# A change to a kernel

A Trainium2 kernel in raw Bass. Each change is traced through the code before it is run; then its result is given, and at the end why.

## The inputs

From the reference program:

~~~python
D_MODEL = 1024
BATCH = 1
SEQ = 256
DEPTH = 2
ROPE_THETA = 10000.0
EPS = 1e-6
LN_EPS = 1e-5
MLA_H = 8
MLA_NOPE = 64
MLA_ROPE = 32
MLA_V = 64
Q_LORA = 256
KV_LORA = 128
ATTN_BLOCK = 128
GDN_H = 4
GDN_DK = 128
GDN_DV = 128
CONV_W = 4
GDN_CHUNK = 64
ML_H = 4
ML_DK = 64
ML_DV = 128
ML_CHUNK = 64
SWA_H = 8
SWA_KV = 2
SWA_D = 64
WINDOW = 128
N_EXPERTS = 64
N_GROUPS = 8
TOPK_GROUPS = 4
TOP_K = 8
D_EXPERT = 256
D_SHARED = 256
ROUTED_SCALE = 2.5
DISPATCH_BLOCK = 128
DN_ALPHA = (2 * DEPTH) ** 0.25
DN_BETA = (8 * DEPTH) ** -0.25
EV_SIZES = (Q_LORA, KV_LORA + MLA_ROPE, GDN_H * GDN_DK, GDN_H * GDN_DK, GDN_H * GDN_DV, GDN_H, GDN_H, GDN_H * GDN_DV)
OD_SIZES = (ML_H * ML_DK, ML_H * ML_DK, ML_H * ML_DV, ML_H, ML_H, ML_H * ML_DV, SWA_H * SWA_D, SWA_KV * SWA_D, SWA_KV * SWA_D)
EV_IN = sum(EV_SIZES)
OD_IN = sum(OD_SIZES)
EV_MIX = MLA_H * MLA_V + GDN_H * GDN_DV
OD_MIX = ML_H * ML_DV + SWA_H * SWA_D
kernel_name = "hybrid_mla_gdn_mlstm_swa_moe_deepnorm"
~~~

The reference program's inputs, by name, type and shape:

~~~text
x: float32 [1, 256, 1024]
positions: int32 [1, 256]
ev_w_in: float32 [1, 1024, 2472]
mla_q_norm: float32 [1, 256]
mla_w_qb: float32 [1, 256, 768]
mla_kv_norm: float32 [1, 128]
mla_w_kvb: float32 [1, 128, 1024]
gdn_conv: float32 [1, 4, 1536]
gdn_a_log: float32 [1, 4]
gdn_dt_bias: float32 [1, 4]
gdn_norm: float32 [1, 128]
ev_w_out: float32 [1, 1024, 1024]
od_w_in: float32 [1, 1024, 2312]
mlstm_b_i: float32 [1, 4]
mlstm_b_f: float32 [1, 4]
mlstm_norm: float32 [1, 512]
swa_sinks: float32 [1, 8]
od_w_out: float32 [1, 1024, 1024]
ln1_g: float32 [2, 1024]
ln1_b: float32 [2, 1024]
router_w: float32 [2, 1024, 64]
router_b: float32 [2, 64]
moe_w_gate: float32 [2, 64, 1024, 256]
moe_w_up: float32 [2, 64, 1024, 256]
moe_w_down: float32 [2, 64, 256, 1024]
shared_w_gate: float32 [2, 1024, 256]
shared_w_up: float32 [2, 1024, 256]
shared_w_down: float32 [2, 256, 1024]
ln2_g: float32 [2, 1024]
ln2_b: float32 [2, 1024]
~~~

## The kernel

This version passes the check below. Parts that the changes do not touch are left out, as marked.

~~~python
from contextlib import ExitStack
import numpy as np
import concourse.bass as bass
from concourse import mybir
F32 = mybir.dt.float32
BF16 = mybir.dt.bfloat16
F32R = mybir.dt.float32r
I32 = mybir.dt.int32
ALU = mybir.AluOpType
ACT = mybir.ActivationFunctionType
AX = mybir.AxisListType
P = 128
D = 1024
S = 256
NT = S // P
KD = D // P
BANK = 512
N_EXP = 64
# ... lines 19 to 22 left out
FE = 256
KF = FE // P
CAPACITY = 32
SLOTS = NT * CAPACITY
PAIRS = N_EXP // 2
MAX_OVER = 64
RESID_OFFSET = 221120
SHARED_OFFSET = 204736
# ... lines 31 to 38 left out
NEG = -1e30
# ... lines 40 to 46 left out
LH, LK, LV = 4, 64, 128
# ... lines 48 to 85 left out
def persistent(ctx, nc):
    def sb(name, shape, dt=F32):
        return ctx.enter_context(nc.sbuf_tensor(name, shape, dt))
    k = named()
    k.x = sb("x_tokens", [P, NT, D])
# ... lines 91 to 93 left out
    k.w_down_both = sb("w_down_ring", [P, 4, KF, D])
    k.w_down = [k.w_down_both[:, i] for i in range(4)]
    k.ln = sb("ln_gain_bias", [P, 2, D])
# ... lines 97 to 106 left out
    k.router_b = sb("router_b_sb", [P, N_EXP])
    k.gate_bias = sb("mlstm_gate_bias", [LH, 2])
    k.ident = sb("identity", [P, P])
    k.ident_bf = sb("identity_bf", [P, P], BF16)
    k.ones = sb("ones", [P, P])
# ... lines 112 to 125 stand in the diff
    nc.vector.memset(k.ones_bf[:], 1.0)
    nc.vector.memset(k.no_later[:], 0.0)
# ... lines 128 to 134 stand in the diff
def constants_gpsimd(nc, k, s, pool):
    step = Chain(pool, s.constants)
    step(nc.gpsimd.iota(k.slot_no[:], [[1, CAPACITY]], base=1, channel_multiplier=0,
                        allow_small_or_imprecise_dtypes=True))
    step(nc.gpsimd.iota(k.pass_no[:], [[1, 1]], base=0, channel_multiplier=1,
                        allow_small_or_imprecise_dtypes=True))
    pool.wait_ge(s.zeros, 1)
    step(nc.gpsimd.affine_select(out=k.ident[:], in_=k.ident[:], pattern=[[-1, P]],
                                 compare_op=ALU.not_equal, fill=1.0, base=0, channel_multiplier=1))
    step(nc.gpsimd.tensor_copy(k.ident_bf[:], k.ident[:]))
    step(nc.gpsimd.affine_select(out=k.before_bf[:], in_=k.ones_bf[:], pattern=[[1, P]],
                                 compare_op=ALU.is_gt, fill=0.0, base=0, channel_multiplier=-1))
    step(nc.gpsimd.affine_select(out=k.earlier8[:], in_=k.earlier8[:], pattern=[[1, GROUPS], [-1, GROUPS]],
                                 compare_op=ALU.is_gt, fill=0.0, base=0, channel_multiplier=0))
    step(nc.gpsimd.affine_select(out=k.upto[:], in_=k.ones[:], pattern=[[1, P]],
                                 compare_op=ALU.is_ge, fill=0.0, base=0, channel_multiplier=-1))
    step(nc.gpsimd.affine_select(out=k.no_later[:, P:2 * P], in_=k.no_later[:, P:2 * P], pattern=[[-1, P]],
                                 compare_op=ALU.is_ge, fill=NEG, base=0, channel_multiplier=1))
    step(nc.gpsimd.affine_select(out=k.no_later_T[:], in_=k.no_later_T[:], pattern=[[1, P]],
                                 compare_op=ALU.is_ge, fill=NEG, base=0, channel_multiplier=-1))
    step(nc.gpsimd.affine_select(out=k.off_strict[:], in_=k.off_strict[:], pattern=[[-1, P]],
                                 compare_op=ALU.is_gt, fill=-NEG, base=0, channel_multiplier=1))
    step(nc.gpsimd.affine_select(out=k.block8[:], in_=k.block8[:], pattern=[[-8, P // 8], [0, 8]],
# ... lines 158 to 168 stand in the diff
                                          ALU.mult, ALU.add)
def statistics(nc, dve, step, w, t, half):
    return nc.vector.bn_stats(w.bn[:, t, half, :], w.resid[:, t, half * BANK:(half + 1) * BANK])
def gain_centred(nc, k, w, t, centre, op):
# ... lines 173 to 178 left out
                total=sb("total", [P, 1]), off_mean=sb("off_mean", [P, 1]), squares=sb("squares", [P, 1]))
EXPERT_SEMAPHORES = dict(
    experts="router gu0 gu1 dn0 dn1 dn_extra",
    moe="mixed variance1 root1 normed1 tables shared_w shared_wd xT_psum xT dve x_high parts logits scores selected places "
            "table_sb table_dram "
            "table_back shared_up shared_h shared_silu shared_hT_psum shared_hT "
            "match match_bf quad_gates slot_gates gates_read silu h up gather_a gather_b xsel_a xsel_b turned turned_sb "
            "gates matchT match_turned high_a high_b low_a low_b "
            "down_a down_b combined "
            "y_ready variance root resid1 centred1 act_ln normed stored eps")
def load_up(sp, k, d, layer, slot, pair, which, sem):
    sp.dma_start(k.w_up[slot][:].rearrange("p a k f -> p (a k f)").unsqueeze(1).unsqueeze(1),
                 d.moe_up[layer, bass.ds(pair, 1), :, bass.ds(which, 1)].rearrange("i p j n -> p i j n")).then_inc(sem, 16)
def load_down(sp, place, d, layer, pair, which, sem):
    sp.dma_start(place.rearrange("p j n -> p (j n)").unsqueeze(1).unsqueeze(1),
# ... lines 194 to 207 left out
def output_and_experts(nc, k, d, layer, x, s, border, chunks, mixer, out=None, fetch_next=None):
    end = STAGE_OFFSET
    def at(name, shape, dt, offset):
        return nc.alloc_sbuf_tensor_at(f"moe{layer}_{name}", shape, dt, offset=offset)
    def sb(name, shape, dt=F32):
        nonlocal end
        place, size = end, int(np.prod(shape[1:])) * (2 if dt is BF16 else 4)
        end += -(-size // 32) * 32
        assert end <= SHARED_OFFSET
        return at(name, shape, dt, place)
    w1 = named(**layer_norm_tiles(lambda n, sh: sb(f"mix_{n}", sh), at("mix_resid", [P, NT, D], F32, RESID_OFFSET)))
    w = named(**layer_norm_tiles(sb, at("resid", [P, NT, D], F32, RESID_OFFSET)))
    x_low = at("x_low", [P, NT, KD, P], F32R, RESID_OFFSET)
    x_high = sb("x_high", [P, NT, KD, P], F32R)
    match = sb("match", [P, NT, 8, CAPACITY], F32R)
    match_bf = sb("match_bf", [P, 8, NT, CAPACITY], BF16)
    quad_gates = sb("quad_gates", [P, NT, 8, 3], BF16)
    xsel = sb("x_selected", [P, KD, 8 * SLOTS])
# ... lines 226 to 232 stand in the diff
    slot_gate = sb("slot_gate", [P, 4])
    hT = at("hT", [P, KF * P], F32, end)
    score = sb("score", [P, NT, N_EXP])
    biased = sb("biased", [P, NT, N_EXP])
# ... lines 237 to 262 left out
    back_i = at("back_i", [P, MAX_OVER, 4], I32, SHARED_OFFSET + 15 * D)
    back = at("back", [P, MAX_OVER, 4], F32, SHARED_OFFSET + 13 * D)
    shifted = at("shifted", [P, NT, 2], F32, SHARED_OFFSET + 14 * D)
    extra_down_both = at("w_down_extra", [P, 2, KF, D], F32, SHARED_OFFSET - 2 * 4 * KF * D)
# ... lines 267 to 277 left out
    def pe_up(slots, i, taken=None):
        for kk in range(KD):
            if taken is not None and kk == KD - 2:
                nc.tensor.wait_ge(s.xsel_a, taken)
            if taken is not None and kk == KD - 1:
# ... lines 283 to 288 left out
    def pe_gather(taken, matched):
        pe_wait = nc.tensor.wait_ge
        pe_wait(s.match, matched)
        for kk in range(KD):
            if kk >= 3:
                pe_wait((s.xsel_a, s.xsel_b)[(kk - 3) % 2], taken + (kk - 3) // 2 + 1)
            for t in range(NT):
                cols = slice(t * 8 * CAPACITY, (t + 1) * 8 * CAPACITY)
                for part in (x_high, x_low):
                    last = nc.tensor.matmul(k.psum[:, gather_bank[kk], cols], part[:, t, kk, :],
                                            match[:, t].rearrange("p e s -> p (e s)"), start=part is x_high, stop=part is x_low)
            last.then_inc((s.gather_a, s.gather_b)[kk % 2], 1)
    def pe_gather_two(bank):
        for c in range(4):
            for t in range(NT):
                cols = slice(c * P + t * 2 * CAPACITY, c * P + (t + 1) * 2 * CAPACITY)
                for part in (x_high, x_low):
                    last = nc.tensor.matmul(k.psum[:, bank, cols], part[:, t, 4 * (bank - 4) + c, :],
                                            match[:, t, 0:2, :].rearrange("p e s -> p (e s)"), start=part is x_high,
                                            stop=part is x_low)
# ... lines 309 to 313 left out
    def pe_slot_gates(pairs=4):
        for j in range(pairs):
            for e in range(2):
                for t in range(NT):
                    own = (e * NT + t) * CAPACITY
                    last = nc.tensor.matmul(k.psum[own:own + CAPACITY, 7, 3 * j:3 * j + 3], match_bf[:, 2 * j + e, t, :],
                                            quad_gates[:, t, 2 * j + e, :], start=True, stop=True)
        return last
    def pe_turn(early=False):
        for j in range(KF):
            last = nc.tensor.transpose(k.psum[:, turn_bank(early), j * P:(j + 1) * P], h[:, j * P:(j + 1) * P], k.ident[:])
        return last
    def pe_turn_match(pairs=4):
        for i in range(pairs):
# ... lines 328 to 340 stand in the diff
                last = nc.tensor.matmul(k.psum[e * SLOTS:(e + 1) * SLOTS, bank, :], hT[:, j * P + e * SLOTS:j * P + (e + 1) * SLOTS],
                                        places[e][:, j, half * BANK:(half + 1) * BANK],
                                        start=j == 0, stop=j == KF - 1)
        return last
    def flat(ap):
        return ap.rearrange("p a b -> p (a b)")
    gu, dn = [x.gu0, x.gu1], [x.dn0, x.dn1]
    def sync(sp):
# ... lines 349 to 355 left out
        sp.dma_start(k.mixT[:].rearrange("p k t -> p (k t)"), d.shared_down[layer]).then_inc(s.shared_wd, 16)
        sp.wait_ge(s.normed1, NT)
        for i, src in enumerate((d.ln2_g, d.ln2_b)):
            sp.dma_start(k.ln[:, i, :], src[layer:layer + 1].to_broadcast([P, D])).then_inc(s.tables, 16)
# ... lines 360 to 373 left out
        with sp.Fori(3, PAIRS // 2) as i:
# ... lines 375 to 379 left out
        with sp.If(n_over > 0):
            sp.wait_ge(s.combined, PAIRS)
            with sp.Fori(0, (n_over + 1) // 2) as i:
                experts = [sp.value_load(k.over_dram[bass.ds(2 * i + j, 1), 0:1], min_val=0,
                                         max_val=N_EXP - 1) for j in range(2)]
                sp.wait_ge(s.combined, i + PAIRS + 2)
# ... lines 386 to 388 left out
        if fetch_next is not None:
            fetch_next(sp)
        if out is not None:
# ... lines 392 to 394 left out
            sp.dma_start(out[P:, 0:BANK], k.x[:, 1, 0:BANK]).then_inc(s.stored, 16)
            sp.wait_ge(s.stored, 48)
    def tensor(pe):
# ... lines 398 to 400 left out
        for t in range(NT):
            mixer.mixed_tile(pe, t)
            for half in range(2):
                output_product(nc, k, t, half, chunks, begin=False).then_inc(s.mixed, 1)
        def turn_x(t):
            pe.wait_ge(s.normed1, t + 1)
            for b in range(2):
                for c in range(4):
                    last = nc.tensor.transpose(k.psum[:, 4 + b, c * P:(c + 1) * P], k.x[:, t, 4 * b + c:D:KD], k.ident[:])
# ... lines 410 to 417 left out
        def shared_up(t, rows):
            for kk in rows:
# ... lines 420 to 432 left out
        last = nc.tensor.matmul(k.psum[0:MAX_OVER, 0, 2 * N_EXP:(2 + NT) * N_EXP], k.ones_bf[:, 0:MAX_OVER], chosen,
                                start=True, stop=True)
# ... lines 435 to 442 left out
        def shared_down(t, half):
            for j in range(KF):
                nc.tensor.matmul(k.psum[:, 2 * t + half, :], shT[:, t, j, :], shared_wd[:, j, half * BANK:(half + 1) * BANK],
                                 start=False, stop=True, skip_group_check=True)
        def first_two_pairs():
# ... lines 448 to 453 left out
            pe_turn(early=True).then_inc(s.turned, 1)
# ... lines 455 to 457 left out
            pe_turn_match().then_inc(s.match_turned, 1)
            pe.wait_ge(s.turned_sb, 1)
# ... lines 460 to 464 left out
            for t in range(NT):
                for j in range(KF):
                    last = nc.tensor.transpose(k.psum[:, 6, (t * KF + j) * P:(t * KF + j + 1) * P],
                                               sh[:, t, j * P:(j + 1) * P], k.ident[:])
            last.then_inc(s.shared_hT_psum, 1)
            pe.wait_ge(s.matchT, 1)
            pe.wait_ge(s.low_a, 1)
            pe.wait_ge(s.low_b, 1)
            pe_combine(0, 0, begin=True)
            pe_turn(early=True).then_inc(s.turned, 1)
            pe_combine(0, 1, begin=True).then_inc(s.combined, 1)
            pe.wait_ge(s.turned_sb, 2)
            pe.wait_ge(dn[1], 16)
            pe_down(k.w_down[2:4], 0, 4).then_inc(s.down_a, 1)
            pe_down(k.w_down[2:4], 1, 7).then_inc(s.down_b, 1)
            pe.wait_ge(s.shared_hT, 1)
        def pair(q, i, first=False, final=False):
            p, par = 4 * q + i, i % 2
# ... lines 483 to 489 left out
            pe.wait_ge(s.low_a, p)
            pe.wait_ge(s.low_b, p)
            pe.wait_ge(s.matchT, q + 1 if i else q)
            if i == 3 and not final:
                pe_gather(4 * (q + 1), q + 2)
                pe.wait_ge(s.quad_gates, q + 2)
# ... lines 496 to 508 stand in the diff
            if first and i == 2:
                pe.wait_ge(s.shared_wd, 16)
                shared_down(0, 0)
                shared_down(0, 1)
            pe.wait_ge(s.turned_sb, p + 1)
# ... lines 514 to 531 left out
            pair(QUADS - 1, i, final=True)
        pe.wait_ge(s.table_back, 16)
        n_over = pe.value_load(k.over_dram[0:1, 2:3], min_val=0, max_val=MAX_OVER)
        pair(QUADS - 1, 3, final=True)
        shared_down(1, 0)
# ... lines 537 to 552 stand in the diff
                pe_gather_two(4)
                pe_gather_two(5).then_inc(s.gather_a, 1)
                pe.wait_ge(s.xsel_a, i + 4 * QUADS + 1)
                pe.wait_ge(s.xsel_b, i + 4 * QUADS + 1)
                pe.wait_ge(gu[1], 64 * i + 16 * (PAIRS // 2) + 16 + 64)
                pe_up((2, 3), 0).then_inc(s.up, 1)
                pe.wait_ge(s.h, i + PAIRS + 1)
                pe_turn(early=True)
                pe_turn_match(1).then_inc(s.turned, 1)
                pe.wait_ge(s.turned_sb, 2 * i + PAIRS + 2)
                pe_down(k.w_down[2:4], 0, 4)
# ... lines 564 to 569 stand in the diff
        mixer.scalar(act)
        act.wait_ge(s.eps, 1)
        nc.scalar.activation(w1.early[:], w1.ln_eps[:], ACT.Sqrt)
        def root1(t):
            act.wait_ge(s.variance1, t + 1)
            nc.scalar.activation(w1.root[:, t:t + 1], w1.meanvar[:, t, 1:2], ACT.Sqrt,
                                 bias=w1.ln_eps[:, 0:1]).then_inc(s.root1, 1)
        def take_xT(t):
            for b in range(2):
                act.wait_ge(s.xT_psum, 2 * t + b + 1)
                nc.scalar.copy(k.xT[:, 4 * b:4 * b + 4, t * P:(t + 1) * P],
                               k.psum[:, 4 + b, :].rearrange("p (c n) -> p c n", c=4)).then_inc(s.xT, 1)
        def high_part(t):
            act.wait_ge(s.normed1, t + 1)
            nc.scalar.copy(x_high[:, t], k.x[:, t, :].rearrange("p (c k) -> p k c", k=KD)).then_inc(s.x_high, 1)
# ... lines 585 to 600 left out
        def take_selected(taken):
            for c in range(KD // 2):
                act.wait_ge(s.gather_a, taken + c + 1)
                nc.scalar.copy(filled(2 * c), gathered(2 * c)).then_inc(s.xsel_a, 1)
        take_selected(0)
        def take_silu(p):
            act.wait_ge(s.up, p + 1)
            nc.scalar.activation(silu[:], up_ps[:, 0:FE], ACT.Silu).then_inc(s.silu, 1)
        def take_turned(p, early=False):
            act.wait_ge(s.turned, p + 1)
# ... lines 611 to 620 stand in the diff
            act.wait_ge(s.down_b, p + 1)
            nc.scalar.copy(high[:, BANK:], last_ps).then_inc(s.high_b, 1)
        def pair(q, i, final=False):
            p = 4 * q + i
            take_silu(p)
# ... lines 626 to 655 left out
        with act.If(n_over > 0):
            with act.Fori(0, (n_over + 1) // 2) as i:
                act.wait_ge(s.gather_a, i + 4 * QUADS + 1)
                for to, of in zip(two_filled(0), two_gathered(4)):
                    last = nc.scalar.copy(to, of)
                last.then_inc(s.xsel_a, 1)
                act.wait_ge(s.up, i + PAIRS + 1)
# ... lines 663 to 671 stand in the diff
        if layer == 0:
            act.wait_ge(border.cleared, 1)
        nc.scalar.activation(w.early[:], w.ln_eps[:], ACT.Sqrt)
        last_root(act, 0)
        if out is not None:
# ... lines 677 to 680 left out
            nc.scalar.activation(w.off_mean[:], w.total[:], ACT.Copy, scale=-1.0 / D).then_inc(s.centred1, 1)
# ... lines 682 to 685 left out
            nc.scalar.activation(w.root[:, 1:2], w.squares[:], ACT.Sqrt, scale=1.0 / D, bias=w.ln_eps[:, 0:1]).then_inc(s.root, 1)
            act.wait_ge(s.normed, 3)
            act.dma_start(out[P:, BANK:], k.x[:, 1, BANK:]).then_inc(s.stored, 16)
# ... lines 689 to 691 left out
    def gpsimd(pool):
# ... lines 693 to 695 left out
        pool.wait_ge(s.gates, 1)
# ... lines 697 to 703 left out
    def vector(dve):
# ... lines 705 to 707 left out
        step = Chain(dve, s.dve)
# ... lines 709 to 757 left out
        def match_matrix(q):
            slot = over(over(k.slot_no[:], 1, 8), 1, NT)
            places = over(place[:, :, bass.ds(8 * q, 8)], 3, CAPACITY)
# ... lines 761 to 781 left out
        nc.vector.tensor_copy(gate_parts[:, :, :, 2], gate[:]).then_inc(s.gates, 1)
# ... lines 783 to 786 left out
        step(nc.vector.tensor_scalar(over1[:], count[:], CAPACITY + 0.5, None, ALU.is_gt))
        for n in range(2, P // CAPACITY):
            step(nc.vector.tensor_scalar(over2[:], count[:], n * CAPACITY + 0.5, None, ALU.is_gt))
# ... lines 790 to 799 left out
        step(nc.vector.tensor_scalar(table[:, 1:2], table[:, 1:2], 1.0, float(CAPACITY), ALU.add, ALU.mult))
# ... lines 801 to 810 left out
        def take_low(p):
            dve.wait_ge(s.high_a, p + 1)
            nc.vector.tensor_tensor(low[:, 0:BANK], k.psum[:, 4, :], high[:, 0:BANK], ALU.subtract).then_inc(s.low_a, 1)
            dve.wait_ge(s.high_b, p + 1)
            nc.vector.tensor_tensor(low[:, BANK:], last_ps, high[:, BANK:], ALU.subtract).then_inc(s.low_b, 1)
        def pair(q, i, final=False):
            p = 4 * q + i
            gated_h(q, i)
            if i == 2 and not final:
                dve.wait_ge(s.match_turned, q + 1)
# ... lines 821 to 845 left out
        with dve.If(n_over > 0):
            nc.vector.tensor_copy(back[:], back_i[:]).then_inc(s.gates, 1)
            dve.wait_ge(s.gates, 2)
            dve.wait_ge(s.combined, PAIRS + 1)
            slot = over(k.slot_no[:], 1, NT)
            with dve.Fori(0, (n_over + 1) // 2) as i:
                experts = [dve.value_load(k.over_dram[bass.ds(2 * i + j, 1), 0:1], min_val=0,
                                          max_val=N_EXP - 1) for j in range(2)]
                dve.wait_ge(s.combined, i + PAIRS + 2)
                for j, e in enumerate(experts):
# ... lines 856 to 859 left out
                    nc.vector.tensor_tensor(match_bf[:, j], slot, over(shifted[:, :, j], 2, CAPACITY), ALU.is_equal)
                    nc.vector.tensor_tensor(match[:, :, j, :], slot, over(shifted[:, :, j], 2, CAPACITY),
# ... lines 862 to 870 left out
                dve.wait_ge(s.silu, i + PAIRS + 1)
# ... lines 872 to 874 left out
                dve.wait_ge(s.high_a, 2 * i + PAIRS + 2)
                nc.vector.tensor_tensor(low[:, 0:BANK], k.psum[:, 4, :], high[:, 0:BANK], ALU.subtract).then_inc(s.low_a, 1)
                nc.vector.tensor_tensor(low[:, BANK:], last_ps, high[:, BANK:], ALU.subtract).then_inc(s.low_a, 1)
        dve.wait_ge(s.tables, 32)
        for half in range(2):
            dve.wait_ge(s.y_ready, half + 1)
# ... lines 881 to 884 left out
        def residual1():
            for half in range(2):
                dve.wait_ge(s.y_ready, 2 + half + 1)
                residual(nc, k, w, 1, half).then_inc(s.resid1, 1)
        if out is not None:
# ... lines 890 to 894 left out
        if out is None:
            for half in range(2):
                dve.wait_ge(s.y_ready, 2 + half + 1)
# ... lines 898 to 907 left out
        if out is None:
            scale_shifted(nc, k, w, 1).then_inc(s.normed, 1)
        else:
            for half in range(2):
                part = slice(half * BANK, (half + 1) * BANK)
# ... lines 913 to 917 left out
EVEN_SEMAPHORES = dict(
    evp="small w1 w2 vec lat_psum lat g_psum tap conv g freq angle sines",
    mla="root normed latT_psum latT q_psum kv_psum q_sb kv_sb q_ready k_ready "
        "qkT_psum qT kT scores masked max probs scaled turned pT mixed done act_ssq",
    gdn="z_psum z vec_gates act_gates gates wide cum_psum cum decay_in decay masks "
# ... lines 923 to 941 left out
        last = nc.tensor.matmul(place, w[:, kk, (c % GH) * P:(c % GH + 1) * P], k.xT[:, kk, :],
                                start=kk == 0, stop=kk == KD - 1)
# ... lines 944 to 947 left out
        last = nc.vector.scalar_tensor_tensor(y, raw[:, i:i + S], e.cols[:, i * G_CHUNKS + c:i * G_CHUNKS + c + 1],
                                              y, ALU.mult, ALU.add)
# ... lines 950 to 954 left out
def even_first_loads(sp, k, d, first):
    xT, w0 = k.xT[:].rearrange("p k t -> p (k t)"), latent_columns(k)
    for quarter, here in enumerate((first.in_0, first.in_1, first.in_2, first.in_3)):
        of = lambda n: slice(quarter * n // 4, (quarter + 1) * n // 4)
# ... lines 959 to 962 left out
def attention_tensor(nc, pe, s, k, a, meanwhile=None):
    for t in range(NT):
# ... lines 965 to 974 left out
        if meanwhile is not None:
            meanwhile(t)
        for half in range(2):
# ... lines 978 to 980 left out
            for kt in range(t + 1):
                for i in range(4):
                    last = nc.tensor.transpose(k.psum[:, 2 * half + kt, i * P:(i + 1) * P],
                                               a.pr[:, 4 * half + i, kt * P:(kt + 1) * P], k.ident[:])
            last.then_inc(s.turned, 1)
        for half in range(2):
# ... lines 987 to 994 left out
            last.then_inc(s.done, 1)
def attention_scalar(nc, act, s, k, a, meanwhile=None):
    for t in range(NT):
        keys = (t + 1) * P
        act.wait_ge(s.max, t + 1)
        for h in range(HEADS):
            nc.scalar.activation(a.pr[:, h, 0:keys], a.pr[:, h, 0:keys], ACT.Exp, bias=a.nb[:, h:h + 1], scale=a.scale,
                                 accum_out=a.den[:, h:h + 1]).then_inc(s.probs, 1)
        if a.sinks is not None:
            act.wait_ge(s.sunk, t + 1)
            nc.scalar.activation(a.sunk[:], a.sunk[:], ACT.Exp).then_inc(s.sink_exp, 1)
        if meanwhile is not None:
            meanwhile(t)
        for half in range(2):
            act.wait_ge(s.turned, 2 * t + half + 1)
            if t:
                act.wait_ge(s.done, half + 1)
            for kt in range(t + 1):
                nc.scalar.copy(a.pT[:, half, kt, :], k.psum[:, 2 * half + kt, :]).then_inc(s.pT, 1)
def attention_vector(nc, dve, step, s, k, a, meanwhile=None):
    for t in range(NT):
        keys = (t + 1) * P
        for b in range(4):
            dve.wait_ge(s.scores, 4 * t + b + 1)
            if t:
                dve.wait_ge(s.turned, 2)
# ... lines 1021 to 1025 left out
        if a.sinks is None:
            nc.vector.tensor_scalar(a.nb[:], a.mx[:], -a.scale, None, ALU.mult).then_inc(s.max, 1)
        else:
            step(nc.vector.scalar_tensor_tensor(a.mx[:], a.mx[:], a.scale, a.sinks[:], ALU.mult, ALU.max))
            nc.vector.tensor_scalar(a.nb[:], a.mx[:], -1.0, None, ALU.mult).then_inc(s.max, 1)
            nc.vector.tensor_tensor(a.sunk[:], a.sinks[:], a.mx[:], ALU.subtract).then_inc(s.sunk, 1)
        for half in range(2):
# ... lines 1033 to 1043 left out
        for half in range(2):
            dve.wait_ge(s.done, 2 * t + half + 1)
# ... lines 1046 to 1057 left out
def log1p_exp_vector(nc, dve, step, done, act_done, before, x, out, w):
    step(nc.vector.scalar_tensor_tensor(w.mag, x, -1.0, x, ALU.mult, ALU.max))
    nc.vector.engine_nop().then_inc(done, 1)
    dve.wait_ge(act_done, before + 1)
    step(nc.vector.tensor_scalar(w.u, w.t, 1.0, None, ALU.add))
    nc.vector.engine_nop().then_inc(done, 1)
# ... lines 1064 to 1072 left out
def log1p_exp_scalar(nc, act, vec_done, done, before, w):
    act.wait_ge(vec_done, 1)
    nc.scalar.activation(w.t, w.mag, ACT.Exp, scale=-1.0).then_inc(done, 1)
    act.wait_ge(vec_done, 2)
    nc.scalar.activation(w.log, w.u, ACT.Ln).then_inc(done, 1)
def even_mixer(nc, k, d, e, first, x, border, s, m, g):
# ... lines 1079 to 1138 left out
    MH, QK, HR = MLA_H, MLA_QK, MLA_R // 2
# ... lines 1140 to 1142 left out
    a = named(pr=qk[:, 0:MH * S].rearrange("p (h c) -> p h c", h=MH), pT=pT, mx=mx, nb=nb, den=den, dinv=dinv,
              scale=float(QK ** -0.5), mask=k.no_later, sinks=None, chunk=0,
# ... lines 1145 to 1151 left out
    bank = lambda b: k.psum[:, b, :]
# ... lines 1153 to 1156 left out
    def sync(sp):
# ... lines 1158 to 1170 left out
        for i, src in enumerate((d.ln1_g, d.ln1_b)):
            sp.dma_start(k.ln[:, i, :], src[0:1].to_broadcast([P, D])).then_inc(k.s_out_w, 16)
        for half, (used, n) in enumerate(((s.g_psum, QK_CHUNKS), (s.g_psum, G_CHUNKS))):
# ... lines 1174 to 1176 left out
    def tensor(pe):
# ... lines 1178 to 1190 left out
        pe.wait_ge(border.constants, CONSTANT_STEPS)
        def summed_gates():
            pe.wait_ge(g.gates, 1)
# ... lines 1194 to 1378 left out
        output_product(nc, k, 0, 0, ATTENTION, begin=True)
# ... lines 1380 to 1388 left out
        output_product(nc, k, 0, 1, ATTENTION, begin=True)
# ... lines 1390 to 1395 left out
        output_product(nc, k, 1, 0, ATTENTION, begin=True)
# ... lines 1397 to 1411 left out
    def scalar(act):
        act.wait_ge(k.s_gdn_w, 32)
        nc.scalar.activation(ea[:], e.a_log[:], ACT.Exp).then_inc(g.act_gates, 1)
        for t in range(NT):
            act.wait_ge(s.lat_psum, t + 1)
            nc.scalar.copy(e.lat[:, t, :], k.psum[:, 5 + t, 0:EV_LAT + 2 * GH]).then_inc(s.lat, 1)
        act.wait_ge(s.lat, NT)
        nc.scalar.activation(w.tb, beta, ACT.Exp, scale=-1.0).then_inc(g.act_gates, 1)
# ... lines 1420 to 1427 left out
        nc.scalar.activation(root[:, :, 0], ssq[:, :, 0], ACT.Sqrt, bias=k.eps[:, 0:1], scale=1.0 / Q_LORA).then_inc(m.root, 1)
        nc.scalar.activation(root[:, :, 1], ssq[:, :, 1], ACT.Sqrt, bias=k.eps[:, 0:1], scale=1.0 / KV_LORA).then_inc(m.root, 1)
        def raw_chunk(c):
            act.wait_ge(s.g_psum, c + 1)
            nc.scalar.copy(raw[:, c, PAD:], k.psum[:, c % 4, 0:S]).then_inc(s.tap, 1)
# ... lines 1433 to 1435 left out
        def raw_v_chunk(c):
            act.wait_ge(s.g_psum, QK_CHUNKS + c + 1)
            nc.scalar.copy(v_raw[:, c, PAD:], k.psum[:, 4 + c % 2, 0:S]).then_inc(s.tap, 1)
        def take_latents(t):
# ... lines 1440 to 1444 left out
            for half in range(2):
                both = k.psum[:, (6, 2)[t] + half, :].rearrange("p (h c) -> p h c", c=MLA_N + MLA_V)
                nc.scalar.copy(kc[:, t, 4 * half:4 * half + 4, 0:MLA_N], both[:, :, 0:MLA_N]).then_inc(m.kv_sb, 1)
                nc.scalar.copy(mv[:, t, 4 * half:4 * half + 4, :], both[:, :, MLA_N:]).then_inc(m.kv_sb, 1)
# ... lines 1449 to 1451 left out
        nc.scalar.activation(flat(k.cos[:]), flat(turns[:]), ACT.Sin, bias=k.eps[:, 1:2], scale=-1.0).then_inc(s.sines, 1)
        for c in range(1, QK_CHUNKS):
            raw_chunk(c)
            silu_chunk(c - 1)
            if c == 5:
                act.wait_ge(m.latT_psum, 1)
                act.wait_ge(s.small, 32)
                for i in range(2):
                    nc.scalar.activation(latT[:, i, :], k.psum[:, 7, i * S:(i + 1) * S], ACT.Copy,
                                         scale=e.cols[:, n_conv + i:n_conv + i + 1]).then_inc(m.latT, 1)
                nc.scalar.activation(latT[:, 2, :], k.psum[:, 4, 0:S], ACT.Copy,
                                     scale=e.cols[:, n_conv + 2:n_conv + 3]).then_inc(m.latT, 1)
# ... lines 1464 to 1468 left out
        for b in range(4):
            act.wait_ge(m.qkT_psum, b + 1)
            nc.scalar.copy(mqT[:, 2 * b:2 * b + 2, :].rearrange("p h c -> p (h c)"), k.psum[0:QK, b, :]).then_inc(m.qT, 1)
# ... lines 1472 to 1475 left out
        for t in range(NT):
            nc.scalar.activation(D_t[:, t, :], D_t[:, t, :], ACT.Exp).then_inc(g.decay, 1)
            nc.scalar.activation(Dn[:, t, :], Dn[:, t, :], ACT.Exp, scale=-1.0).then_inc(g.decay, 1)
        def meanwhile(t):
            if t == 0:
                act.wait_ge(g.z_psum, 1)
                nc.scalar.copy(e.z[:, 0, :], k.psum[:, 1, :]).then_inc(g.z, 1)
# ... lines 1483 to 1486 left out
        for t in range(NT):
            act.wait_ge(g.nat_psum, t + 1)
            nc.scalar.copy(q[:, t, :], bank(6 + t)).then_inc(g.nat_a, 1)
# ... lines 1490 to 1501 left out
        def take_turned(i, t):
            act.wait_ge(g.T_psum, 3 * t + i + 1)
            nc.scalar.copy((qT, kT, kbT)[i][:, :, t * P:(t + 1) * P], heads(bank((6, 4, 2)[i] + t))).then_inc(g.T_a, 1)
        act.wait_ge(g.z_psum, NT)
        nc.scalar.copy(e.z[:, 1, :], bank(0)).then_inc(g.z, 1)
        take_turned(0, 0)
        take_turned(2, 0)
        for t in range(NT):
            act.wait_ge(g.nat_psum, 4 + t + 1)
            nc.scalar.copy(v[:, t, :], bank((1, 3)[t])).then_inc(g.nat_a, 1)
# ... lines 1512 to 1514 left out
        nc.scalar.copy(qgT1[:], heads(bank(1))).then_inc(g.T_a, 1)
# ... lines 1516 to 1528 left out
        nc.scalar.copy(st[:], bank(2)).then_inc(g.st, 1)
        for t in range(NT):
            act.wait_ge(g.step_psum, (4, 6)[t])
            nc.scalar.copy(o[:, t, :], bank(3 + 4 * t)).then_inc(g.o_sb, 1)
            act.wait_ge(g.ssq, 2 + t + 1)
            nc.scalar.activation(rs[:, 0, t, :], l2[:, 0, t, :], ACT.Sqrt, bias=k.eps[:, 0:1], scale=1.0 / GD).then_inc(g.root, 1)
        for t in range(NT):
            act.wait_ge(g.onT, t + 1)
            nc.scalar.copy(k.mixT[:, 4:8, t * P:(t + 1) * P], heads(bank(4 + t))).then_inc(g.mixed, 1)
    def gpsimd(pool):
# ... lines 1539 to 1545 left out
        pool.wait_ge(g.gates, 1)
# ... lines 1547 to 1549 left out
        pool.wait_ge(m.done, 4)
# ... lines 1551 to 1563 left out
    def vector(dve, step):
        step(nc.vector.memset(raw[:, :, 0:PAD], 0.0))
        step(nc.vector.memset(v_raw[:, :, 0:PAD], 0.0))
        dve.wait_ge(border.constants, CONSTANT_STEPS)
# ... lines 1568 to 1591 left out
        nc.vector.engine_nop().then_inc(g.gates, 1)
# ... lines 1593 to 1668 left out
        one = over(k.ident[:], 1, H)
# ... lines 1670 to 1722 left out
        last = nc.tensor.matmul(k.psum[:, 2 * t + half, :], k.mixT[:, c, t * P:(t + 1) * P], columns_of(k, 2 + half)[:, c, :],
                                start=begin and c == chunks[0], stop=True, skip_group_check=True)
    return last
def even_shared(ctx, nc, k, w):
    def sb(name, shape, dt=F32):
        return ctx.enter_context(nc.sbuf_tensor(f"ev_{name}", shape, dt))
# ... lines 1729 to 1752 left out
def odd_mixer(nc, k, d, x, moe, border, p, w, m):
# ... lines 1754 to 1768 left out
    rows = {n: take(n, [LH, S]) for n in ("decay", "rest", "stab")}
# ... lines 1770 to 1799 left out
    bank = lambda b: k.psum[:, b, :]
# ... lines 1801 to 1803 left out
    def first_loads(sp):
# ... lines 1805 to 1807 left out
        sp.wait_ge(moe.up, PAIRS - 1)
        sp.dma_start(columns_of(k, 1), win[:, :, OD_SQ:OD_SK]).then_inc(p.sq_w, 16)
        sp.dma_start(columns_of(k, 0), win[:, :, 0:OD_V]).then_inc(p.qk_w, 16)
        sp.wait_ge(moe.down_b, PAIRS - 1)
        sp.dma_start(kv_w[:, :, 0:KV], win[:, :, OD_SK:OD_END]).then_inc(p.kv_w, 16)
        sp.dma_start(kv_w[:, :, KV:KVG], win[:, :, OD_GATES:OD_O]).then_inc(p.kv_w, 16)
    def sync(sp):
        sp.wait_ge(moe.y_ready, 2 * NT)
# ... lines 1816 to 1820 left out
        for i, src in enumerate((d.ln1_g, d.ln1_b)):
            sp.dma_start(k.ln[:, i, :], src[1:2].to_broadcast([P, D])).then_inc(p.out_w, 16)
# ... lines 1823 to 1825 left out
        for half, used in enumerate((w.v_psum, w.o_psum)):
            sp.wait_ge(used, NT)
            sp.dma_start(columns_of(k, 2 + half),
                         d.od_w_out[0][:, half * BANK:(half + 1) * BANK].rearrange("(c p) n -> p c n", p=P)).then_inc(p.out_w, 16)
    def tensor(pe):
# ... lines 1831 to 1878 left out
        def meanwhile(t):
# ... lines 1880 to 1885 left out
            else:
# ... lines 1887 to 1890 left out
                pe.wait_ge(m.rows, 1)
# ... lines 1892 to 1909 left out
        output_product(nc, k, 0, 0, WINDOWED, begin=True)
# ... lines 1911 to 1918 left out
        output_product(nc, k, 0, 1, WINDOWED, begin=True)
        output_product(nc, k, 1, 0, WINDOWED, begin=True)
    def mixed_tile(pe, t):
        def turned(u):
# ... lines 1923 to 1926 left out
            last.then_inc(m.turned, 1)
# ... lines 1928 to 1932 left out
    def scalar(act):
        def take_xT(t):
            for b in range(2):
                act.wait_ge(p.xT_psum, 2 * t + b + 1)
                nc.scalar.copy(k.xT[:, 4 * b:4 * b + 4, t * P:(t + 1) * P], bank(4 + b).rearrange("p (c n) -> p c n", c=4)).then_inc(p.xT, 1)
        def take_kv(t):
            act.wait_ge(p.skv_psum, t + 1)
            kv = k.psum[:, kv_bank[t], 0:KVG]
            nc.scalar.copy(sk_raw[:, t].rearrange("p g c -> p (g c)"), kv[:, 0:KV // 2]).then_inc(p.skv, 1)
            nc.scalar.copy(sv[:, t].rearrange("p g c -> p (g c)"), kv[:, KV // 2:KV]).then_inc(p.skv, 1)
            nc.scalar.copy(nat_gates[:, t, :], kv[:, KV:KVG]).then_inc(p.skv, 1)
        def take_sq(t):
            act.wait_ge(p.sq_psum, t + 1)
            nc.scalar.copy(sq[:, t].rearrange("p h c -> p (h c)"), bank(sq_bank[t])).then_inc(p.sq, 1)
# ... lines 1947 to 1954 left out
        nc.scalar.copy(flat(mqT[:]), bank(2)).then_inc(p.mqT, 1)
# ... lines 1956 to 1961 left out
        for b in range(2):
            act.wait_ge(w.qT_psum, b + 1)
            nc.scalar.copy(flat(qT[:, 2 * b:2 * b + 2, :]), bank(6 + b)).then_inc(w.qT, 2)
        def meanwhile(t):
            for u in range(NT):
                if t == 0:
                    act.wait_ge(w.v_psum, u + 1)
                    nc.scalar.copy(v1[:, u, :, 0:LV], heads(bank(1 + 2 * u))).then_inc(w.v, 1)
# ... lines 1970 to 1975 left out
        nc.scalar.activation(flat(floor[:]), flat(cols[:, NT:, :]), ACT.Exp, scale=-1.0).then_inc(m.floor, 1)
# ... lines 1977 to 1986 left out
        for t in range(NT):
            act.wait_ge(m.ssq, t + 1)
            nc.scalar.activation(root[:, t, :], ssq[:, t, :], ACT.Sqrt, bias=k.eps[:, 0:1], scale=1.0 / LV).then_inc(m.root, 1)
        for t in range(NT):
            act.wait_ge(m.turned, t + 1)
            nc.scalar.copy(k.mixT[:, 0:H, t * P:(t + 1) * P], heads(bank(4 + t))).then_inc(m.mixed, 1)
    def gpsimd(pool):
        pool.wait_ge(moe.y_ready, 2 * NT)
# ... lines 1995 to 1999 left out
        nc.gpsimd.affine_select(out=window[:, 0:P], in_=window[:, 0:P], pattern=[[1, P]],
                                compare_op=ALU.is_gt, fill=NEG, base=0, channel_multiplier=-1).then_inc(p.mask, 1)
        nc.gpsimd.affine_select(out=window[:, P:], in_=window[:, P:], pattern=[[-1, P]],
                                compare_op=ALU.is_ge, fill=NEG, base=0, channel_multiplier=1).then_inc(p.mask, 1)
# ... lines 2004 to 2008 left out
    def vector(dve, step):
        dve.wait_ge(border.cleared, 1)
        step(nc.vector.memset(off[:], 0.0))
        half, own = WD // 2, slice(MLA_R // 2, None)
# ... lines 2013 to 2033 left out
        def meanwhile(t):
            if t == 0:
# ... lines 2036 to 2041 left out
                nc.vector.engine_nop().then_inc(m.rows, 1)
# ... lines 2043 to 2079 left out
    return named(sync=sync, tensor=tensor, mixed_tile=mixed_tile, scalar=scalar, gpsimd=gpsimd, vector=vector, vec=p.vec,
                 first_loads=first_loads, over=lambda sp: sp.wait_ge(m.turned, NT))
# ... lines 2082 to 2129 left out
def laid_out(inputs):
# ... lines 2131 to 2137 left out
    rows = [arrays["gdn_conv"][0].reshape(-1, P), arrays["mla_q_norm"][0].reshape(-1, P), arrays["mla_kv_norm"].reshape(-1, P)]
# ... lines 2139 to 2142 left out
    rows = lambda name, *lead: arrays[name].reshape(*lead, P, KD * FE)
# ... lines 2144 to 2165 left out
~~~

## The check

Each version is built for the chip and then run in the instruction-level simulator with its race detector on. The run must end, and the outputs must be finite and agree with the reference within bounds. A version can fail by a data race, a semaphore race, a deadlock, NaN or inf, wrong values, a read of memory that it has not written, or a refusal by the build. The simulator fills memory that was never written with NaN and refuses most reads of bytes that still belong to an earlier tile.

## Change 1, to the kernel above

~~~diff
--- before.py
+++ after.py
@@ -112,14 +112,12 @@
     k.ones_bf = sb("ones_bf", [P, P], BF16)
     k.before_bf = sb("before_bf", [P, P], BF16)
     k.slot_no = sb("slot_no", [P, CAPACITY])
-    k.slot_group = sb("slot_group", [P, 2 * NT])
-    k.own_tile = sb("own_tile", [P, NT])
     k.earlier8 = sb("earlier8", [P, GROUPS, GROUPS])
     k.pass_no = sb("pass_no", [MAX_OVER, 1])
     k.psum = ctx.enter_context(nc.psum_tensor("psum", [P, 8, BANK], F32))
     k.over_dram = nc.dram_tensor("overflow_table", [MAX_OVER, 4], I32, kind="Internal").ap()
     return k
-CONSTANT_STEPS = 15
+CONSTANT_STEPS = 12
 def constants_vector(nc, k, s):
     nc.vector.memset(k.ident[:], 0.0)
     nc.vector.memset(k.ones[:], 1.0)
@@ -128,7 +126,6 @@
     nc.vector.memset(k.no_later_T[:], 0.0)
     nc.vector.memset(k.off_strict[:], 0.0)
     nc.vector.memset(k.block8[:], 1.0)
-    nc.vector.memset(k.slot_group[:], 1.0)
     nc.vector.memset(k.eps[:, 0:1], RMS_EPS)
     nc.vector.memset(k.eps[:, 1:2], float(np.pi / 2))
     nc.vector.memset(k.earlier8[:], 1.0).then_inc(s.zeros, 1)
@@ -158,11 +155,6 @@
                                  compare_op=ALU.is_ge, fill=0.0, base=0, channel_multiplier=1))
     step(nc.gpsimd.affine_select(out=k.block8[:], in_=k.block8[:], pattern=[[8, P // 8], [0, 8]],
                                  compare_op=ALU.is_ge, fill=0.0, base=7, channel_multiplier=-1))
-    step(nc.gpsimd.affine_select(out=k.slot_group[:], in_=k.slot_group[:], pattern=[[-CAPACITY, 2 * NT]],
-                                 compare_op=ALU.is_ge, fill=0.0, base=0, channel_multiplier=1))
-    step(nc.gpsimd.affine_select(out=k.slot_group[:], in_=k.slot_group[:], pattern=[[CAPACITY, 2 * NT]],
-                                 compare_op=ALU.is_ge, fill=0.0, base=CAPACITY - 1, channel_multiplier=-1))
-    step(nc.gpsimd.tensor_tensor(k.own_tile[:], k.slot_group[:, 0:NT], k.slot_group[:, NT:], ALU.add))
 def residual(nc, k, w, t, half):
     cols = slice(half * BANK, (half + 1) * BANK)
     return nc.vector.scalar_tensor_tensor(w.resid[:, t, cols], k.x[:, t, cols], ALPHA, k.psum[:, 2 * t + half, :],
@@ -226,7 +218,7 @@
     shared_w = at("shared_weights", [P, 2, KD, FE], F32, SHARED_OFFSET)
     high = at("out_high", [P, D], F32R, SHARED_OFFSET)
     low = at("out_low", [P, D], F32R, SHARED_OFFSET + 4 * D)
-    matchT = at("matchT", [P, NT, 4, P], F32R, SHARED_OFFSET + 8 * D)
+    matchT = at("matchT", [P, 4, P], F32R, SHARED_OFFSET + 8 * D)
     shared_wd = k.mixT[:].rearrange("p (j c) t -> p j (c t)", j=KF)
     silu = sb("silu", [P, FE])
     h = sb("h", [P, FE])
@@ -328,13 +320,20 @@
             last = nc.tensor.matmul(k.psum[:, 5, i * P:(i + 1) * P], match_bf[:, 2 * i:2 * i + 2].rearrange("p e t s -> p (e t s)"),
                                     k.ident_bf[:], start=True, stop=True)
         return last
-    def pe_combine(i, t, halves=(0, 1), begin=False):
-        for half in halves:
-            for o in (high, low):
-                last = nc.tensor.matmul(k.psum[:, 2 * t + half, :], matchT[:, t, i, :],
-                                        o[:, half * BANK:(half + 1) * BANK], start=begin and o is high, stop=True,
-                                        skip_group_check=True)
+    def pe_combine(i, step, begin=False, done=None):
+        for o in (high, low):
+            for half in range(2):
+                for t in range(NT):
+                    e = half if step == 0 else 1 - half
+                    rows = slice((e * NT + t) * CAPACITY, (e * NT + t + 1) * CAPACITY)
+                    bank = (half, 2 + half)[t]
+                    last = nc.tensor.matmul(k.psum[:, bank, :], matchT[rows, i, :], o[rows, half * BANK:(half + 1) * BANK],
+                                            start=begin and step == 0 and o is high, stop=True, skip_group_check=True)
+                    if done is not None and o is low:
+                        last.then_inc(done, 1)
         return last
+    def pe_part_steps():
+        return nc.tensor.transpose(k.psum[:, 6, 0:P], k.ident[:], k.ident[:])
     def pe_down(places, half, bank):
         for j in range(KF):
             for e in range(2):
@@ -496,13 +495,9 @@
                 pe.wait_ge(s.match_bf, q + 2)
                 pe.wait_ge(s.xsel_b, 4 * q + 7)
                 pe_slot_gates().then_inc(s.slot_gates, 1)
-                pe.wait_ge(s.h, p + 1)
-                pe_turn().then_inc(s.turned, 1)
-                pe_combine(2, 0)
-            else:
-                pe_combine((i - 1) % 4, 0)
-                pe.wait_ge(s.h, p + 1)
-                pe_turn().then_inc(s.turned, 1)
+            pe_combine((i - 1) % 4, 0)
+            pe.wait_ge(s.h, p + 1)
+            pe_turn().then_inc(s.turned, 1)
             pe_combine((i - 1) % 4, 1).then_inc(s.combined, 1)
             if i == 0:
                 pe_turn_match().then_inc(s.match_turned, 1)
@@ -537,16 +532,14 @@
         pe.wait_ge(s.low_a, PAIRS)
         pe.wait_ge(s.low_b, PAIRS)
         with pe.If(n_over < 1):
-            for t in range(NT):
-                if t == 1:
-                    shared_down(1, 1)
-                for half in range(2):
-                    pe_combine(3, t, (half,)).then_inc(s.y_ready, 1)
+            pe_combine(3, 0)
+            shared_down(1, 1)
+            pe_combine(3, 1, done=s.y_ready)
         with pe.If(n_over > 0):
+            pe_combine(3, 0).then_inc(s.combined, 1)
             shared_down(1, 1)
-            for t in range(NT):
-                pe_combine(3, t).then_inc(s.combined, 1)
-            nc.tensor.transpose(k.psum[:, 6, 0:P], k.ident[:], k.ident[:]).then_inc(s.combined, 1)
+            pe_combine(3, 1).then_inc(s.combined, 1)
+            pe_part_steps().then_inc(s.combined, 1)
             with pe.Fori(0, (n_over + 1) // 2) as i:
                 pe.wait_ge(s.match_bf, 2 * i + QUADS + 2)
                 pe_slot_gates(1)
@@ -564,6 +557,7 @@
                 pe_down(k.w_down[2:4], 1, 7).then_inc(s.down_b, 1)
                 pe.wait_ge(s.low_a, 2 * i + PAIRS + 2)
                 pe_combine(0, 0)
+                pe_part_steps()
                 pe_combine(0, 1).then_inc(s.combined, 1)
             nc.tensor.transpose(k.psum[:, 6, 0:P], k.ident[:], k.ident[:]).then_inc(s.y_ready, 2 * NT)
     def scalar(act):
@@ -611,10 +605,7 @@
             nc.scalar.copy(hT[:], k.psum[:, turn_bank(early), 0:FE]).then_inc(s.turned_sb, 1)
         def take_match(q):
             act.wait_ge(s.match_turned, q + 1)
-            for t in range(NT):
-                last = nc.scalar.activation(matchT[:, t].rearrange("p i n -> p (i n)"), k.psum[:, 5, :], ACT.Copy,
-                                            scale=k.own_tile[:, t:t + 1])
-            last.then_inc(s.matchT, 1)
+            nc.scalar.copy(matchT[:].rearrange("p i n -> p (i n)"), k.psum[:, 5, :]).then_inc(s.matchT, 1)
         def take_high(p):
             act.wait_ge(s.down_a, p + 1)
             nc.scalar.copy(high[:, 0:BANK], k.psum[:, 4, :]).then_inc(s.high_a, 1)
@@ -663,9 +654,7 @@
                 nc.scalar.activation(silu[:], up_ps[:, 0:FE], ACT.Silu).then_inc(s.silu, 1)
                 act.wait_ge(s.turned, i + PAIRS + 1)
                 nc.scalar.copy(hT[:], last_ps[:, 0:FE]).then_inc(s.turned_sb, 1)
-                for t in range(NT):
-                    last = nc.scalar.activation(matchT[:, t, 0, :], k.psum[:, 5, 0:P], ACT.Copy, scale=k.own_tile[:, t:t + 1])
-                last.then_inc(s.turned_sb, 1)
+                nc.scalar.copy(matchT[:, 0, :], k.psum[:, 5, 0:P]).then_inc(s.turned_sb, 1)
                 act.wait_ge(s.down_b, i + PAIRS + 1)
                 nc.scalar.copy(high[:, 0:BANK], k.psum[:, 4, :]).then_inc(s.high_a, 1)
                 nc.scalar.copy(high[:, BANK:], last_ps).then_inc(s.high_a, 1)
~~~

### Trace

1. Hunks in order.
   - `persistent`: drops `slot_group` and `own_tile`. `CONSTANT_STEPS` goes from 15 to 12.
   - `constants_vector`: one memset dropped. `constants_gpsimd`: two `affine_select` and one `tensor_tensor` dropped.
   - `matchT`: `[P, NT, 4, P]` becomes `[P, 4, P]`, same offset.
   - `pe_combine`: takes a step; 32-row operands, banks 0 to 3, optional `done` increments. `pe_part_steps` is new and writes bank 6.
   - `pair` on PE: the combine's step 0 now always precedes `pe_turn`.
   - PE tail: `y_ready` increments come from `pe_combine(3, 1, done=s.y_ready)`; the overflow branch is regrouped.
   - Overflow loop: `pe_part_steps` between two combine steps.
   - `take_match` and the overflow copy: one plain copy each instead of two scaled ones.

2. Constants. The remaining Chain steps are two iotas, `ident`, `ident_bf`, `before_bf`, `earlier8`, `upto`, `no_later`, `no_later_T`, `off_strict`, and two for `block8`. That is 12, so `dve.wait_ge(border.constants, CONSTANT_STEPS)` can be met. The last vector memset still raises `s.zeros`. Every printed use of `own_tile` or `slot_group` is removed; left-out lines cannot be checked for others.

3. Is the new `matchT` the right matrix? `pe_turn_match` transposes `match_bf[:, 2i:2i+2]` as "p (e t s)", so partition (e·2+t)·32+s holds slot s of expert e, tile t. Bank 5 has 4·128 columns, and the copy fills `[P, 4, P]` = 512 columns on all partitions. The old code zeroed the rows of the other tile with `own_tile`. The new code reads only `rows = (e * NT + t) * CAPACITY` onward, so no masking is needed. In `high` and `low` expert e starts at partition e·SLOTS = 64e, the same order. The operands agree.

4. Combine arithmetic, step 0 (`e = half`), per `o`: rows 0–31 to bank 0, rows 32–63 to bank 2, rows 64–95 to bank 1, rows 96–127 to bank 3. Step 1 (`e = 1 - half`): rows 64–95 to bank 0, rows 96–127 to bank 2, rows 0–31 to bank 1, rows 32–63 to bank 3. Each bank receives both experts of its tile, high and low: complete. `start` is true only for `begin`, step 0, high, so each bank is opened once and step 1 accumulates even though it is also passed `begin=True`.

5. Do row tiles collide? The Trainium skill's PSUM page says different row tiles may not access one bank at the same time, and TensorE does not prevent it. Inside a step each bank has a single row tile: bank 0 is only rows 0–31 in step 0. Between steps the tile for bank 0 changes to rows 64–95. In `pair` the full 128-row `pe_turn` stands between; in `first_two_pairs` likewise. In the no-overflow tail and in the overflow branch the full-row `shared_down(1, 1)` stands between, and in the loop `pe_part_steps`. A full-row instruction uses every row group, and the TensorE page has matmuls start and complete in program order. Between step 1 and the next step 0 stand `pe_down`'s full-row products. This closes. Starts 0, 32, 64 and 96 are legal row positions for both operands.

6. Buffer reuse. For i = 3 in q = 0, `pe_combine(2, 0)` now runs before the wait on `s.h`; `low_a`, `low_b` ≥ p and `matchT` ≥ q+1 are waited on above it. `take_match(q)` overwrites `matchT` after `match_turned`, which PE raises after both steps at i = 0. `high` is overwritten after `down_a` and `down_b`, and `pe_down` comes after the combine on the in-order PE. Ordered.

7. `s.combined`. First pairs give 1 and each later `pair` 1, giving 31 for PAIRS = 32. The overflow branch then adds 1, 1 and 1: 32, 33, 34, matching the waits `PAIRS`, `PAIRS + 1`, `i + PAIRS + 2` at i = 0. The totals are as before. In the loop `pe_part_steps` writes bank 6 after `s.h` has reached `i + PAIRS + 1`; which bank `up_ps` names is left out, but the DVE's `h` follows its read of the up product. No printed reader remains there.

8. `s.y_ready` without overflow. The old tail nested t outside half: increments 1, 2, 3, 4 stood for banks 0, 1, 2, 3. The new increments follow `for half in range(2): for t in range(NT)` with `bank = (half, 2 + half)[t]`:
   - first increment: half 0, t 0, bank 0;
   - second: half 0, t 1, bank 2;
   - third: half 1, t 0, bank 1;
   - fourth: half 1, t 1, bank 3.

   Do the consumers follow this new order? The vector engine keeps `dve.wait_ge(s.y_ready, half + 1)` for half 0, 1, then in `residual1` `dve.wait_ge(s.y_ready, 2 + half + 1)` followed by `residual(nc, k, w, 1, half)`. `residual` reads `k.psum[:, 2 * t + half, :]`. So tile 1 waits for 3 and reads bank 2, and waits for 4 and reads bank 3: both covered.

9. Tile 0: half 0 waits for 1 and reads bank 0, complete. Half 1 waits for 2. The body under that wait is left out, but the thresholds 1 and 2 with tile 1 taking 3 and 4 place tile 0 there, with bank 1 in its half 1. At value 2 the completed low matmuls are those of banks 0 and 2. The low matmul of rows 0–31 into bank 1 carries the third increment. Nothing printed holds the DVE until it completes: the only wait at this read is `half + 1` = 2. The DVE's read of bank 1 and PE's accumulating write of it are therefore unordered. Its first residual may delay the read in time, but that is not an order.

10. Is another order possible through the overflow branch? There all four come at once with `2 * NT` on a final transpose, after every combine, so that branch is safe. The fault needs one layer with `n_over` = 0. The mean load is 128·8/64 = 16 tokens per expert and tile against CAPACITY 32, so a layer without overflow is likely.

11. Weighing. The counts, the row mapping and the row-tile separation all close. The one fault is the permuted `y_ready` sequence: a wait of 2 now certifies bank 2 while tile 0's second half needs bank 1. It is unordered on every schedule that takes the no-overflow branch, and the race detector should report it before any value comparison. The remaining doubt is the left-out residual line and the branch taken. The forecast is a data race on PSUM bank 1 between the last combine and the DVE's residual.

Verdict before the run: it fails with a data race (chance of passing: 7 in 100).

### Result

The version failed with a data race.

~~~text
PsumBankConflict: PSUM bank conflict (core 0): PE WRITE(psum) and the earlier PE WRITE(psum) both use PSUM bank 0, partitions 0-31, and nothing orders them: the earlier instruction is PE instruction #691 and engine PE is only synchronized with PE instructions through #682. PSUM collision: two Tensor Engine matmuls from different row tiles (stationary operands at SBUF partitions 0 and 64, tiling mode 32x128) write the same PSUM bank quadrant (partitions 0-127 and 0-127) without ordering. The PE array runs different row tiles of one tiling mode concurrently; on trn2 this is NRT error 1004 (PSUM_COLLISION) at 4 or more fp32 columns per matmul and silently wrong sums at 1-2 columns.
Prior Instruction I-1589 :  PE Matmult out=[dt.float32@psum_set:[[4096, 128], [1, 512]]] in=[dt.float32r@moe0_out_low_192_set:[[1024, 32], [1, 512]], dt.float32r@moe0_matchT_193_set:[[512, 32], [1, 128]]] start_tensor_calc=False stop_tensor_calc=True tile_size=(32, 128) tile_position=(0, 0) 
Current Instruction I-1595 :  PE Matmult out=[dt.float32@psum_set:[[4096, 128], [1, 512]]] in=[dt.float32r@moe0_out_high_191_set+65536:[[1024, 32], [1, 512]], dt.float32r@moe0_matchT_193_set+32768:[[512, 32], [1, 128]]] start_tensor_calc=False stop_tensor_calc=True tile_size=(32, 128) tile_position=(64, 0) 
~~~

## Trying a fix

The message pairs two PE writes of bank 0. I-1589, #691, is step 0's `low` product at row position (0, 0). I-1595 is step 1's `high` product at (64, 0). Three more `low` products and the two transposes of `pe_turn(early=True)` stand between, as in `first_two_pairs`, yet PE is synchronized only through #682. `bank = (half, 2 + half)[t]` with the swapped `e` sets this off, and the full-row separators supply no order that the race detector counts. The repair here puts a completion wait between steps in every caller. `s.turned`, `s.combined` and `s.match_turned` can carry it without a new semaphore. Later step 0s are covered by their `low_a` waits. Trace steps 8 and 9 name a separate slip, `y_ready` reaching 2 before bank 1; putting `t` outermost mends it.

~~~diff
--- before.py
+++ after.py
@@ -323,6 +323,6 @@
     def pe_combine(i, step, begin=False, done=None):
         for o in (high, low):
-            for half in range(2):
-                for t in range(NT):
+            for t in range(NT):
+                for half in range(2):
                     e = half if step == 0 else 1 - half
                     rows = slice((e * NT + t) * CAPACITY, (e * NT + t + 1) * CAPACITY)
@@ -472,4 +472,5 @@
             pe_combine(0, 0, begin=True)
             pe_turn(early=True).then_inc(s.turned, 1)
+            pe.wait_ge(s.turned, 2)
             pe_combine(0, 1, begin=True).then_inc(s.combined, 1)
             pe.wait_ge(s.turned_sb, 2)
@@ -499,4 +500,5 @@
             pe.wait_ge(s.h, p + 1)
             pe_turn().then_inc(s.turned, 1)
+            pe.wait_ge(s.turned, p + 1)
             pe_combine((i - 1) % 4, 1).then_inc(s.combined, 1)
             if i == 0:
@@ -533,10 +535,12 @@
         pe.wait_ge(s.low_b, PAIRS)
         with pe.If(n_over < 1):
-            pe_combine(3, 0)
+            pe_combine(3, 0).then_inc(s.combined, 1)
             shared_down(1, 1)
+            pe.wait_ge(s.combined, PAIRS)
             pe_combine(3, 1, done=s.y_ready)
         with pe.If(n_over > 0):
             pe_combine(3, 0).then_inc(s.combined, 1)
             shared_down(1, 1)
+            pe.wait_ge(s.combined, PAIRS)
             pe_combine(3, 1).then_inc(s.combined, 1)
             pe_part_steps().then_inc(s.combined, 1)
@@ -558,5 +562,6 @@
                 pe.wait_ge(s.low_a, 2 * i + PAIRS + 2)
                 pe_combine(0, 0)
-                pe_part_steps()
+                pe_part_steps().then_inc(s.match_turned, 1)
+                pe.wait_ge(s.match_turned, i + QUADS + 1)
                 pe_combine(0, 1).then_inc(s.combined, 1)
             nc.tensor.transpose(k.psum[:, 6, 0:P], k.ident[:], k.ident[:]).then_inc(s.y_ready, 2 * NT)
~~~

Each step 1 now waits for an increment that PE raises after step 0, so both row tiles of a bank are ordered; every awaited increment is already issued, so no deadlock follows. With `t` outermost, `y_ready` certifies banks 0, 1, 2, 3. The counts are 2, `p + 1`, 32 and `i + QUADS + 1`. The risks are an unseen use of `combined` or `match_turned`, and whether 128-row products mixed with 32-row ones in a bank also need a wait. Chance of passing: 77 in 100.

The patched version passed the check.

The pass confirms that completion waits between the two steps satisfy the checker; the patched version was not run on a chip. The patch cures the reported fault and keeps the 32-row combine. Waiting on `s.turned` also holds step 1 until `pe_turn` has completed. The new loop order closes `y_ready` by recount, but no run tested it alone, nor is it known whether the check took the overflow branch.

## Why change 1 failed

The deciding rule is in the message and on the Trainium skill's PSUM page: different row tiles may not access one bank at once, and software must synchronise them. The kernel before the change used all 128 rows of `matchT`, so its combine had no row tiles.

Whether a chip is harmed is unclear: the rule is the chip's, but whether an intervening full-row transpose separates the tiles was not run.

The trace in hindsight. The verdict of a failure was right, but its forecast named the wrong pair: the report is PE against PE on bank 0, not step 9's PE against DVE on bank 1. Step 5 met the real place and closed it falsely: "This closes" rested on full-row instructions and program-order completion, with no semaphore wait between the steps. Step 11 repeats it in "The one fault".

The `y_ready` order of steps 8 and 9 recounts as banks 0, 2, 1, 3 and is likely a real second fault, though the tile 0 body is left out and no run reported it. The patched version puts `t` outermost, giving 0, 1, 2, 3.

To carry over. When matmuls of one tiling mode on different row tiles write the same PSUM bank and quadrant, look for a semaphore wait, direct or through a chain of other engines, or an explicit drain, that covers the earlier tile's completion before the later tile's write; another PE matmul or transpose between them did not count as order here.
